# A change to a kernel

A Trainium2 kernel in Tile. Each change is traced through the code before it is run; then its result is given, and at the end why.

## The inputs

From the reference program:

~~~python
D_MODEL = 1024
BATCH = 1
SEQ = 512
DEPTH = 1
DEC_BATCH = 1
DEC_SEQ = 256
PAST_LEN = 128
D_FF = 2816
D_SSM = D_MODEL // 2
SSM_GROUP = 16
N_SSM_GROUPS = D_SSM // SSM_GROUP
SSM_STATE = 64
N_HEADS = 8
QK_NOPE = 64
QK_ROPE = 32
V_HEAD = 64
D_ATTN = N_HEADS * V_HEAD
Q_RANK = (3 * D_MODEL) // 8
KV_RANK = D_MODEL // 4
D_IN = D_SSM + Q_RANK + KV_RANK + QK_ROPE
D_MIX = D_SSM + D_ATTN
Q_BLOCK = 128
ROPE_THETA = 10000.0
EPS = 1e-6
DT_MIN = 1e-3
DT_MAX = 1e-1
kernel_name = 'hybrid_s5_mla_macaron_encoder'
F32 = jnp.float32
_first_inputs = setup_inputs
_narrow_inputs = setup_inputs
~~~

The reference program's inputs, by name, type and shape:

~~~text
x_prompt: float32 [1, 512, 1024]
x_sample: float32 [1, 256, 1024]
g_ffn1_pre: float32 [1, 1024]
w_ffn1_gate: float32 [1, 1024, 2816]
w_ffn1_up: float32 [1, 1024, 2816]
w_ffn1_down: float32 [1, 2816, 1024]
g_ffn1_post: float32 [1, 1024]
g_mix_pre: float32 [1, 1024]
w_in: float32 [1, 1024, 1184]
lam_re_fwd: float32 [1, 32, 64]
lam_im_fwd: float32 [1, 32, 64]
log_dt_fwd: float32 [1, 32]
b_re_fwd: float32 [1, 32, 64, 16]
b_im_fwd: float32 [1, 32, 64, 16]
c_re_fwd: float32 [1, 32, 16, 64]
c_im_fwd: float32 [1, 32, 16, 64]
lam_re_bwd: float32 [1, 32, 64]
lam_im_bwd: float32 [1, 32, 64]
log_dt_bwd: float32 [1, 32]
b_re_bwd: float32 [1, 32, 64, 16]
b_im_bwd: float32 [1, 32, 64, 16]
c_re_bwd: float32 [1, 32, 16, 64]
c_im_bwd: float32 [1, 32, 16, 64]
d_skip: float32 [1, 512]
w_glu: float32 [1, 512, 512]
b_glu: float32 [1, 512]
g_ssm_out: float32 [1, 512]
g_q: float32 [1, 384]
w_uq: float32 [1, 384, 768]
g_kv: float32 [1, 256]
w_ukv: float32 [1, 256, 1024]
g_att_out: float32 [1, 512]
w_out: float32 [1, 1024, 1024]
g_mix_post: float32 [1, 1024]
g_ffn2_pre: float32 [1, 1024]
w_ffn2_gate: float32 [1, 1024, 2816]
w_ffn2_up: float32 [1, 1024, 2816]
w_ffn2_down: float32 [1, 2816, 1024]
g_ffn2_post: float32 [1, 1024]
~~~

## The kernel

This version passes the check below. Parts that the changes do not touch are left out, as marked.

~~~python
from itertools import chain
from contextlib import ExitStack, contextmanager, nullcontext
import numpy as np
import concourse.bass as bass
import concourse.tile as tile
from concourse import mybir
F32 = mybir.dt.float32
F32R = mybir.dt.float32r
AF = mybir.ActivationFunctionType
ALU = mybir.AluOpType
AX = mybir.AxisListType
PSUM = bass.MemoryType.PSUM
D = 1024
DFF = 2816
NT = 768
NJ = 8
EPS = 1e-6
NTILE = NT // 128
NPAIR = DFF // 256
HALF = NT // 2
RUNS = [(64 * j, 64 * j + 64, 0, j) for j in range(NJ)] + [(512 + 32 * j, 544 + 32 * j, 1, j) for j in range(NJ)]
SEQ = (slice(0, 512), slice(512, 768))
def half(i):
    return slice(HALF * i, HALF * i + HALF)
PACE = (2.0, 0.3)
KPACE = 1.1
BACK = 27
WOUT = (35, 36, 37, 38)
AHEAD = 3
ENGINES = {str(getattr(mybir.EngineType, n)) for n in ("PE", "DVE", "Activation", "Pool")}
class Kernel:
    N6, N4, N2 = 20, 15, 6
    def __init__(self, tc, A, outs):
        self.tc, self.nc, self.A, self.outs = tc, tc.nc, A, outs
        self.credit, self.latest = 0, {}
        self.turns, self.free = [0, 0], False
    def s6(self, name, shape, dtype=F32):
        return self.pool.tile([128, *shape], dtype, tag="s6", name=name, bufs=self.N6)
    def w4(self, name, shape, dtype=F32R):
        return self.pool.tile([128, *shape], dtype, tag="w4", name=name, bufs=self.N4)
    def t2(self, name, shape, dtype=F32):
        return self.pool.tile([128, *shape], dtype, tag="t2", name=name, bufs=self.N2)
    def load(self, src, shape, name="raw", tile=None):
        t = (tile or self.w4)(name, shape, F32)
        self.loaded = self.nc.sync.dma_start(t, src)
        return t
    def late(self, dst, src):
        order = mybir.DependencyInfo(mybir.DependencyClass.NoSync, mybir.DependencyReason.DATA)
        i = self.nc.sync.dma_start(dst, src)
        self.tc.add_manual_dep(i.ins, self.loaded.ins.name, order, reason="late")
    def big(self, name, shape):
        return self.pool.tile([128, *shape], F32, tag="a24", name=name, bufs=1)
    def bank(self, tag, shape, name):
        return self.ps.tile(shape, F32, tag=tag, name=name, bufs={"gu": 4, "dn": 2, "bg": 2}[tag])
    def gu(self, shape, name="ps"):
        self.turns[0] += 1
        return self.bank("bg" if self.free and self.turns[0] % 5 == 0 else "gu", shape, name)
    def dn(self, shape, name="ps"):
        self.turns[1] += 1
        return self.bank("bg" if self.free and self.turns[1] % 3 == 0 else "dn", shape, name)
    def bg(self, shape, name="ps"):
        return self.bank("bg", shape, name)
    def split(self, hi, lo, src, eng=None):
        self.nc.scalar.copy(hi, src)
        (eng or self.nc.vector).tensor_tensor(lo, src, hi.bitcast(F32), op=ALU.subtract)
    def opnd(self, src, eng=None):
        t = self.w4("w", [2, 4, 128])
        self.split(t[:, 0], t[:, 1], src, eng)
        return t[:, 0], t[:, 1]
    def wrow(self, src):
        h, l = (self.w4("w", [1024]) for _ in range(2))
        self.split(h, l, src)
        return h, l
    def prod(self, ps, A, B, start, stop):
        for k in range(4):
            first = start and k == 0
            self.nc.tensor.matmul(ps, A[0][:, k, :], B[0][:, k, :], start=first, stop=False, skip_group_check=True)
            self.nc.tensor.matmul(ps, A[0][:, k, :], B[1][:, k, :], start=False, stop=False, skip_group_check=True)
            self.nc.tensor.matmul(ps, A[1][:, k, :], B[0][:, k, :], start=False, stop=stop and k == 3, skip_group_check=True)
    def chain(self, ps, pairs):
        for i, (lh, ll, rh, rl) in enumerate(pairs):
            last = i == len(pairs) - 1
            self.nc.tensor.matmul(ps, lh, rh, start=i == 0, stop=False)
            self.nc.tensor.matmul(ps, lh, rl, start=False, stop=False)
            self.nc.tensor.matmul(ps, ll, rh, start=False, stop=last)
    def runs(self, x, t, drams):
        which, n, j0 = (0, 2, 2 * t) if t < 4 else (1, 4, 4 * t - 16)
        rows, k = drams[which][0].rearrange("(k j) d -> j k d", j=NJ), 128 // n
        return [(rows[j0 + i], x[k * i : k * i + k]) for i in range(n)]
    def load_x(self, x, t, drams):
        for src, dst in self.runs(x, t, drams):
            self.nc.sync.dma_start(dst, src)
    def store_x(self, drams, x, t, ch):
        for dst, src in self.runs(x, t, drams):
            self.nc.sync.dma_start(dst[:, ch], src)
    def bcast(self, t, name):
        self.nc.sync.dma_start(t, self.A[name][0, :].partition_broadcast(128))
        return t
    def rms_factor(self, ss, n):
        nc = self.nc
        r = self.small.tile([128, 1], F32, tag="r", name="r", bufs=4)
        if len(ss) > 1:
            nc.gpsimd.tensor_tensor(ss[0], ss[0], ss[1], op=ALU.add)
        nc.gpsimd.tensor_scalar(r, ss[0], 1.0 / n, EPS, op0=ALU.mult, op1=ALU.add)
        nc.gpsimd.tensor_tensor(r, r, self.mhalf, op=ALU.pow)
        return r
    def sumsq(self, src, junk):
        ss = self.small.tile([128, 1], F32, tag="ss", name="ss", bufs=4)
        self.nc.scalar.activation(junk, src, AF.Square, accum_out=ss)
        return ss
    def rms_cols(self, S, n, name):
        nc = self.nc
        ps = self.dn([128, 8], "ps_r")
        for t in range(NTILE):
            nc.tensor.matmul(ps[:, t : t + 1], S[:, 128 * t : 128 * t + 128], self.ones, start=True, stop=True)
        r = self.small.tile([128, NTILE], F32, name=name)
        nc.vector.tensor_scalar(r, ps[:, :NTILE], 1.0 / n, EPS, op0=ALU.mult, op1=ALU.add)
        nc.gpsimd.tensor_tensor(r, r, self.mhalf.broadcast_to([128, NTILE]), op=ALU.pow)
        return r
    def normed(self, xn, x, g, spare):
        r = self.rms_factor([self.sumsq(x, spare)], D)
        self.nc.vector.scalar_tensor_tensor(xn, x, r, g, op0=ALU.mult, op1=ALU.mult)
    def turn(self, xn, t, bl, bank=None):
        nh, c = t // 3, slice(128 * (t % 3), 128 * (t % 3) + 128)
        banks = []
        for kh in range(2):
            if (kh, nh) not in bl["B"]:
                bl["B"][kh, nh] = tuple(self.s6(f"B{kh}{nh}{z}", [4, HALF], F32R) for z in "hl")
            banks.append((bank or self.dn)([128, 4, 128], "ps_t"))
            for k in range(4):
                self.nc.tensor.transpose(banks[kh][:, k, :], xn[:, (4 * kh + k) * 128 : (4 * kh + k + 1) * 128], self.ident)
        def done():
            for kh, ps in enumerate(banks):
                hi, lo = bl["B"][kh, nh]
                self.split(hi[:, :, c], lo[:, :, c], ps)
        return done
    def rows(self, acc, produce, g_post, residual, store, g_pre=None, bl=None):
        X, Y, last = {}, {}, NTILE - 1
        stt, pool = self.nc.vector.scalar_tensor_tensor, self.nc.gpsimd
        for s in range(NTILE + (0 if bl is None else 4)):
            t, u = s - 1, s - 2 if bl is not None else -1
            turning = -1 if bl is None else s - 3 if s <= NTILE else s - 4 if s > NTILE + 1 else -1
            with self.in_order():
                if s < NTILE:
# ... lines 145 to 153 left out
                if turning >= 0:
                    turned = self.turn(Y.pop(turning), turning, bl)
                if 0 <= t < NTILE:
                    stt(Y[t], acc[:, t, :], r_t, g_post, op0=ALU.mult, op1=ALU.mult)
                    pool.tensor_tensor(X[t], X[t], Y[t], op=ALU.add)
                    store(X[t], t, slice(0, D))
                if 0 <= u < NTILE:
                    stt(Y[u], X[u], r_u, g_pre, op0=ALU.mult, op1=ALU.mult)
                if turning >= 0:
                    turned()
                if s < NTILE:
                    done()
                    done = produce(s, 1)
                    if bl is None and s == last:
                        ss = []
                        for h in range(2):
                            ch = slice(512 * h, 512 * h + 512)
                            if h:
                                done()
                            Y[h] = self.s6("y", [512])
                            ss.append(self.sumsq(acc[:, s, ch], Y[h]))
                        r = self.rms_factor(ss, D)
                        for h, eng in enumerate((pool, self.nc.vector)):
                            ch = slice(512 * h, 512 * h + 512)
                            stt(Y[h], acc[:, s, ch], r, g_post[:, ch], op0=ALU.mult, op1=ALU.mult)
                            eng.tensor_tensor(X[s][:, ch], X[s][:, ch], Y[h], op=ALU.add)
# ... lines 180 to 184 left out
    def in_order(self):
        traced = self.nc.cur_bb.bb.instructions
        n = len(traced)
        yield
        order = mybir.DependencyInfo(mybir.DependencyClass.NoSync, mybir.DependencyReason.DATA)
        for i in traced[n:]:
            e = str(i.engine)
            if e in ENGINES:
                if self.latest.get(e):
                    self.tc.add_manual_dep(i, self.latest[e], order, reason="in order")
                self.latest[e] = i.name
    def combos(self, bl, out):
        def whole(kh, nh, eng):
            f = self.s6(f"F{kh}{nh}", [4, HALF])
            hi, lo = bl["B"][kh, nh]
            eng.tensor_tensor(f, hi.bitcast(F32), lo.bitcast(F32), op=ALU.add)
            return f
        def parts(name, src, eng):
            out[name] = h, l = tuple(self.s6(name + z, [4, HALF], F32R) for z in "hl")
            self.nc.scalar.copy(h, src)
            eng.tensor_tensor(l, src, h.bitcast(F32), op=ALU.subtract)
# ... lines 206 to 226 left out
    def group(self, last, calls):
        for n, call in enumerate(calls):
            i = call()
            if n == 0 and last is not None:
                order = mybir.DependencyInfo(mybir.DependencyClass.NoSync, mybir.DependencyReason.DATA)
                self.tc.add_manual_dep(i.ins, last.ins.name, order, reason="one group at a time in a bank")
        return i
    def behind(self, steps, count=1):
        traced = self.nc.cur_bb.bb.instructions
        n = len(traced)
        last = {}
        for i in traced[max(0, n - 400) :]:
            last[str(i.engine)] = i.name
        self.credit += count
        while self.credit >= 1:
            self.credit -= 1
            next(steps, None)
        order = mybir.DependencyInfo(mybir.DependencyClass.NoSync, mybir.DependencyReason.DATA)
        for i in traced[n:]:
            if str(i.engine) in last:
                self.tc.add_manual_dep(i, last[str(i.engine)], order, reason="background")
    def ffn(self, bl, wnames, way_out, n_plain, feed, lead, background=iter(()), read=lambda nh: None):
        nc, A = self.nc, self.A
        tt, stt = nc.vector.tensor_tensor, nc.vector.scalar_tensor_tensor
        wv = {m: A[n][0].rearrange("(h k p) f -> h p k f", h=2, p=128) for m, n in zip("gu", wnames)}
        wd = A[wnames[2]][0]
        B = bl["B"]
# ... lines 254 to 256 left out
        def load_m(m, q, tile=None):
            raws[m, q] = [self.load(wv[m][kh][:, :, 256 * q : 256 * q + 256], [4, 256], tile=tile) for kh in range(2)]
        def load_d(q):
            for f in (2 * q, 2 * q + 1):
                raws["d", f] = self.load(wd[128 * f : 128 * f + 128, :], [D])
        def cut(raw, i):
            return raw[:, :, 128 * i : 128 * i + 128]
        def gate_done(hs, i, nh, ps):
            nc.scalar.activation(hs[:, i, half(nh)], ps, AF.Silu)
        def up_done(hs, q, i, nh, ps):
            s = hs[:, i, half(nh)]
            tt(s, s, ps, op=ALU.mult)
            if (2 * q + i) not in hid:
                hid[2 * q + i] = self.s6("hid", [2, NT], F32R)
            h = hid[2 * q + i]
            self.split(h[:, 0, half(nh)], h[:, 1, half(nh)], s)
        def plain(q):
            ops = {}
            def get(m, i):
                ops[m, i] = [self.opnd(cut(raws[m, q][kh], i), start if m == "g" and q == 0 else None) for kh in range(2)]
# ... lines 277 to 350 left out
        def row_of(qs):
# ... lines 352 to 356 left out
            acc = state["acc"]
            def product(t, dh, bank):
                c, sl = slice(128 * t, 128 * t + 128), slice(512 * dh, 512 * dh + 512)
                ps = bank([128, 512], "ps_d")
                self.chain(ps, [(hid[f][:, 0, c], hid[f][:, 1, c], w[0][:, sl], w[1][:, sl]) for f, w in zip(fs, ws)])
                def done():
                    if first:
                        nc.scalar.copy(acc[:, t, sl], ps)
                    else:
                        tt(acc[:, t, sl], acc[:, t, sl], ps, op=ALU.add)
                return done
            return acc, product
        def down(q, side=background):
            product = row_of([q])[1]
            for t in range(NTILE):
                for dh in range(2):
                    product(t, dh, self.dn)()
                    if side is background:
                        self.behind(side, PACE[1])
                if side is not background:
                    next(side, None)
        read(0)
        load_m("g", 0)
        T, Q = {}, NPAIR - 1
        for q in range(NPAIR):
# ... lines 382 to 398 left out
            U = self.s6("U", [2, 2, HALF])
# ... lines 400 to 409 left out
        for _ in background:
            pass
        acc, product = row_of([Q - 1, Q])
        return way_out(acc, lambda t, dh: product(t, dh, lambda *a: self.bank("gu", *a)))
    def exp(self, new, x):
        nc = self.nc
        y, c = new("e_y"), new("e_c")
        nc.gpsimd.tensor_tensor(y, self.euler.broadcast_to([128, 32]), x, op=ALU.pow)
        e32 = float(np.float32(np.e))
        nc.vector.tensor_scalar(c, x, -(float(np.log(np.float64(e32))) - 1.0), 1.0, op0=ALU.mult, op1=ALU.add)
        nc.vector.tensor_tensor(y, y, c, op=ALU.mult)
        return y
    def cmul(self, t, o, a, b, eng):
        eng.tensor_tensor(t, a[1], b[1], op=ALU.mult)
        eng.tensor_tensor(o[0], a[0], b[0], op=ALU.mult)
        eng.tensor_tensor(o[0], o[0], t, op=ALU.subtract)
        eng.tensor_tensor(t, a[0], b[1], op=ALU.mult)
        eng.tensor_tensor(o[1], a[1], b[0], op=ALU.mult)
        eng.tensor_tensor(o[1], o[1], t, op=ALU.add)
    def ssm_setup(self):
        nc, A = self.nc, self.A
        dirs = (("fwd", slice(0, 64)), ("bwd", slice(64, 128)))
        dma = nc.sync.dma_start
        tt, ts, stt = nc.vector.tensor_tensor, nc.vector.tensor_scalar, nc.vector.scalar_tensor_tensor
        sm = self.s6("ssm_s", [48, 32])
        used = [0]
        def new(_, k=1):
            used[0] += k
            v = sm[:, used[0] - k : used[0], :]
            return v[:, 0, :] if k == 1 else v
        tA, tC = self.s6("ssm_a", [1536]), self.s6("ssm_c", [1088])
        Bm = tA[:, :1024].rearrange("p (g r c) -> p g r c", r=2, g=32)
        QW = [z.rearrange("p (g r i) -> p g r i", g=32, r=2) for z in (tA[:, 1024:], self.t2("ssm_q", [512]))]
        PW = tC[:, :576].rearrange("p (r m g) -> p r m g", r=2, g=32)
        q = [tC[:, 576 + 256 * x : 832 + 256 * x].rearrange("p (i g) -> p i g", i=8) for x in range(2)]
        nat = self.t2("lam_nat", [2, 128])
        ldt = new("ldt")
        for d, s in dirs:
            for ri, p in enumerate(("re", "im")):
                dma(nat[:32, ri, s], A[f"lam_{p}_{d}"][0])
                dma(Bm[s, :, ri, :], A[f"b_{p}_{d}"][0].rearrange("g p c -> p g c"))
            dma(ldt[s, :], A[f"log_dt_{d}"][0, :].partition_broadcast(64))
        for _ in range(4):
            yield
        ps = self.bg([128, 2, 32], "ps_lam")
        for ri in range(2):
            nc.tensor.transpose(ps[:, ri, :], nat[:32, ri, :], self.ident[:32, :32])
        lre, lim = new("lre"), new("lim")
        nc.vector.tensor_copy(lre, ps[:, 0, :])
# ... lines 459 to 463 left out
        tt(ar, lre, dt, op=ALU.mult)
        tt(ai, lim, dt, op=ALU.mult)
        E = self.exp(new, ar)
# ... lines 467 to 471 left out
        ts(n, n, -magic, None, op0=ALU.add)
        left, first = 2 * np.pi, True
        for bits in (8, 8, 8, 24):
            e = 2.0 ** (bits - 1 - np.floor(np.log2(left)))
            c = np.floor(left * e) / e
            stt(r, n, -float(c), ai if first else r, op0=ALU.mult, op1=ALU.add)
            left, first = left - c, False
        lim_pi = float(np.nextafter(np.float32(np.pi), np.float32(0)))
        ts(r, r, lim_pi, -lim_pi, op0=ALU.min, op1=ALU.max)
# ... lines 481 to 484 left out
        tt(cs, cs, cs, op=ALU.mult)
# ... lines 486 to 493 left out
        tt(den, lre, lre, op=ALU.mult)
        tt(t0, lim, lim, op=ALU.mult)
        tt(den, den, t0, op=ALU.add)
        nc.vector.reciprocal(den, den)
        tt(fr, nr, lre, op=ALU.mult)
        tt(t0, ni, lim, op=ALU.mult)
        tt(fr, fr, t0, op=ALU.add)
        tt(fr, fr, den, op=ALU.mult)
        tt(fi, ni, lre, op=ALU.mult)
        tt(t0, nr, lim, op=ALU.mult)
        tt(fi, fi, t0, op=ALU.subtract)
        tt(fi, fi, den, op=ALU.mult)
# ... lines 506 to 516 left out
        yield
        for h, order in ((slice(0, 64), slice(None, None, -1)), (slice(64, 128), slice(None))):
            for r in range(2):
                for x, sign in ((0, 1.0), (1, 2.0 * r - 1)):
                    ts(QW[x][h, :, r, :].rearrange("p g i -> p i g"), q[x][h, order, :], sign, None, op0=ALU.mult)
        yield
        tB, tD = self.s6("ssm_b", [2, 528]), self.s6("ssm_d", [1152])
        fx = new("fx", 4).rearrange("p (x r) g -> p x g r", x=2)
        for r in range(2):
            ts(fx[:, 0, :, r], fr, 1.0, None, op0=ALU.mult)
            ts(fx[:, 1, :, r], fi, 2.0 * r - 1, None, op0=ALU.mult)
        fB, fT = (z.rearrange("p r (g c) -> p g r c", c=16) for z in (tB[:, :, :512], tD[:, :1024].rearrange("p (r x) -> p r x", r=2)))
        spread = [fx[:, x, :, :, None].broadcast_to([128, 32, 2, 16]) for x in range(2)]
        nc.vector.memset(tB[:, :, 512:], 0.0)
        tt(fB, Bm, spread[0], op=ALU.mult)
        tt(fT[:, :, ::-1, :], Bm, spread[1], op=ALU.mult)
        tt(fB, fB, fT, op=ALU.add)
        dma(self.dB, tB)
        yield
        tD = self.s6("ssm_d", [1152])
        PX = [tD[:, 576 * x : 576 * x + 576].rearrange("p (g r i) -> p g r i", g=32, r=2) for x in range(2)]
        for x in range(2):
            for r in range(2):
                sign = -1.0 if x and r else 1.0
                ts(PX[x][0:64, :, r, :].rearrange("p g i -> p i g"), PW[0:64, x], sign, None, op0=ALU.mult)
                ts(PX[x][64:128, :, r, :].rearrange("p g i -> p i g"), PW[64:128, x, ::-1, :], sign, None, op0=ALU.mult)
            yield
        dma(self.dP, tD)
        W = {}
        for b in range(17):
            if b < 16:
                W[b] = self.t2("ssm_w", [512])
                self.product(W[b], self.t2("ssm_t", [512]), Bm, QW, 2 * b, 8)
                yield
            if b:
                ps, w = self.bg([128, 4, 128], "ps_m"), W.pop(b - 1)
                for x in range(4):
                    nc.tensor.transpose(ps[:, x, :], w[:, 128 * x : 128 * x + 128], self.ident)
                stg = self.t2("ssm_stg", [4, 128])
                nc.scalar.copy(stg, ps)
                dma(self.dM[:, 2 * b - 2 : 2 * b].rearrange("p g r n -> p (g r) n"), stg)
                yield
    def product(self, out, tmp, a, b, g0, n):
        tt = self.nc.vector.tensor_tensor
        wide = [128, 4, n, 16]
        a = a[:, g0 : g0 + 2].rearrange("p g r c -> p (g r) c")[:, :, None, :].broadcast_to(wide)
        b0, b1 = (z[:, g0 : g0 + 2].rearrange("p g r i -> p (g r) i")[:, :, :, None].broadcast_to(wide) for z in b)
        to = lambda z: z.rearrange("p (x i c) -> p x i c", x=4, c=16)
        tt(to(out), a, b0, op=ALU.mult)
        tt(tmp.rearrange("p (g r n) -> p g r n", g=2, r=2)[:, :, ::-1, :], a, b1, op=ALU.mult)
        tt(out, out, tmp, op=ALU.add)
    def ssm_back(self):
        nc, A = self.nc, self.A
        dma = nc.sync.dma_start
        tt, stt = nc.vector.tensor_tensor, nc.vector.scalar_tensor_tensor
        tB, tD = self.s6("ssm_b", [1024]), self.s6("ssm_d", [1152])
        CT = tB.rearrange("p (g r c) -> p g r c", r=2, g=32)
        PX = [tD[:, 576 * x : 576 * x + 576].rearrange("p (g r i) -> p g r i", g=32, r=2) for x in range(2)]
        dma(tD, self.dP)
        craw = self.s6("craw", [2, 4, 128])
        for ri, p in enumerate(("re", "im")):
            for d, s in (("fwd", slice(0, 64)), ("bwd", slice(64, 128))):
                dma(craw[:, ri, :, s], A[f"c_{p}_{d}"][0].rearrange("(b g) c p -> (g c) b p", b=4))
        dsk = self.small.tile([64, 16], F32, name="dsk")
        nc.gpsimd.memset(dsk, 0.0)
        for q_ in range(2):
            dma(dsk[32 * q_ : 32 * q_ + 16, :], A["d_skip"][0].rearrange("(b q c) -> q c b", q=2, c=16)[q_])
        mask = self.small.tile([64, 16], F32, name="mask")
        dma(mask, A["c_mask"])
        yield
        for ri in range(2):
            ps = self.bg([128, 4, 128], "ps_c")
            for b in range(4):
                nc.tensor.transpose(ps[:, b, :], craw[:, ri, b, :], self.ident)
            nc.scalar.copy(CT[:, :, ri, :], ps.rearrange("p b (g c) -> p (b g) c", c=16))
        yield
        def matrices(b):
            t = self.s6("ssm_w", [1488])
            v = {"b": b, "CL": t[:, :576].rearrange("p (g r i c) -> p g r i c", g=2, r=2, c=16),
                 "fB": t[:, 1152:1248].rearrange("p (r x) -> p r x", r=2), "KF": t[:64, 1248:1488]}
            dma(v["fB"], self.dB[:, :, 32 * b : 32 * b + 48])
            self.product(t[:, :576], t[:, 576:1152], CT, PX, 2 * b, 9)
            return v
        def outputs(v):
            for s, i0 in ((slice(0, 64), 1), (slice(64, 128), 0)):
                dma(self.dO[s, 2 * v["b"] : 2 * v["b"] + 2].rearrange("p g r n -> p (g r) n"),
                    v["CL"][s, :, :, i0 : i0 + 8, :].rearrange("p g r i c -> p (g r) (i c)"))
        def kernels(v, d):
            s, i0 = ((slice(0, 64), 0), (slice(64, 128), 1))[d]
            b, fB, CL, KF = (v[z] for z in ("b", "fB", "CL", "KF"))
            ps = self.bg([64, 128], "ps_k")
            for g in range(2):
                for x in range(2):
                    nc.tensor.matmul(ps[32 * g : 32 * g + 32, :], fB[s, x, 16 * g : 16 * g + 32],
                                     CL[s, g, x, i0 : i0 + 8, :].rearrange("p i c -> p (i c)"), start=x == 0, stop=x == 1)
            if d == 0:
                nc.scalar.copy(KF[:, 112:240], ps)
                stt(KF[:, 112:128], mask, dsk[:, b : b + 1], KF[:, 112:128], op0=ALU.mult, op1=ALU.add)
            else:
                nc.scalar.copy(KF[:, 0:112], ps[:, 0:112])
                tt(KF[:, 112:128], KF[:, 112:128], ps[:, 112:128], op=ALU.add)
                dma(self.dK[64 * b : 64 * b + 64, :], KF)
        ready = []
        for b in range(17):
            if b < 16:
                ready.append(matrices(b))
            if b:
                v = ready.pop(0)
                outputs(v)
                kernels(v, 0)
                kernels(v, 1)
            yield
    def chunks(self, dram):
        return [(k0, dram[:, a:b].rearrange("(g c) (j k) -> j c g k", c=16, j=NJ)) for k0, a, b in ((0, 0, 512), (64, 512, 768))]
    def mix(self, bl, before):
        nc, A = self.nc, self.A
        tt, ts, stt = nc.vector.tensor_tensor, nc.vector.tensor_scalar, nc.vector.scalar_tensor_tensor
        B = bl["B"]
        w_in = A["w_in"][0].rearrange("(h k p) f -> h p k f", h=2, p=128)
        tok = lambda t: slice(128 * t, 128 * t + 128)
        def columns(c0, n, tile=self.w4):
            raw = [self.load(w_in[kh][:, :, c0 : c0 + 128 * n], [4, 128 * n], tile=tile) for kh in range(2)]
            return ([self.opnd(raw[kh][:, :, 128 * i : 128 * i + 128]) for kh in range(2)] for i in range(n))
        def from_h(op, i, nh, done):
            ps = self.gu([128, HALF])
            for kh in range(2):
                self.prod(ps, op[kh], B[kh, nh], kh == 0, kh == 1)
            done(i, nh, ps)
        uT = [self.s6("uT", [2, NT]) for _ in range(2)]
        U = [self.s6("U", [16, 96]) for _ in range(2)]
        def u_done(i, nh, ps):
            u = uT[i // 2][:, i % 2, half(nh)]
            nc.scalar.copy(u, ps)
            nc.sync.dma_start(self.dU[128 * i : 128 * i + 128, half(nh)], u)
            if i % 2:
                gb = i // 2
                for k0, src in self.chunks(self.dU[256 * gb : 256 * gb + 256, :]):
                    for j in (range(6) if nh == 0 else range(6, 8)) if k0 == 0 else range(8 * nh):
                        q = nc.sync
                        q.dma_start(U[gb][16 * j : 16 * j + 16, :, k0 : k0 + src.shape[3]], src[j])
        cols = columns(0, 2)
        w_u = [next(cols)]
        next(before)
        w_u += [next(cols)]
        more = columns(256, 2, self.s6)
        for i in range(4):
            next(before, None)
            with self.in_order():
                from_h(w_u[i], i, 0, u_done)
                if i < 2:
                    w_u += [next(more)]
        for i in range(4):
            from_h(w_u[i], i, 1, u_done)
        back = self.ssm_back()
        w_q = [*columns(512, 2), *columns(768, 1)]
        XS = self.big("XS", [2, 32, 96])
        for b in range(8):
            raw = self.load(self.dM[:, 4 * b : 4 * b + 4], [4, 2, 128])
            for h in range(2):
                g0 = 4 * b + 2 * h
                ps = self.dn([128, 2, 2, 96], "ps_x")
                for g in range(2):
                    for x in range(2):
                        nc.tensor.matmul(ps[:, g, x, :], raw[:, 2 * h + g, x, :], U[(g0 + g) // 16][:, (g0 + g) % 16, :], start=True, stop=True)
                o = XS[:, :, g0 : g0 + 2, :].rearrange("p r g s -> p g r s")
                nc.scalar.copy(o[0:64, :, :, 1:96], ps[0:64, :, :, 0:95])
                nc.vector.tensor_copy(o[64:128, :, :, 1:64], ps[64:128, :, :, 63:0:-1])
                nc.scalar.copy(o[64:128, :, :, 65:96], ps[64:128, :, :, 95:64:-1])
        nc.gpsimd.memset(XS[:, :, :, 0:65:64], 0.0)
        def recurrence():
            L, step = self.lam8, nc.gpsimd.tensor_tensor
            for s in range(2, 64):
                n = 2 if s < 32 else 1
                cut = lambda v: XS[:, :, :, v : v + 65 : 64] if n == 2 else XS[:, :, :, v : v + 1]
                prev, cur = cut(s - 1), cut(s)
                a, b = (self.small.tile([128, 2, 32, n], F32, tag=z, name=z, bufs=2) for z in ("rec_a", "rec_b"))
                step(a, prev, L[:, 0:1, :, None].broadcast_to([128, 2, 32, n]), op=ALU.mult)
                step(b, prev[:, ::-1], L[:, 1:3, :, None].broadcast_to([128, 2, 32, n]), op=ALU.mult)
                step(a, a, cur, op=ALU.add)
                step(cur, a, b, op=ALU.add)
                yield
        rec = recurrence()
        def steps(n):
            for _ in range(n):
                next(rec, None)
        gq = self.small.tile([128, 3], F32, name="gq")
        self.late(gq, A["g_q"][0].rearrange("(t p) -> p t", p=128))
        qcT = [self.s6("qcT", [2, NT], F32R) for _ in range(3)]
        Sq = self.s6("Sq", [2, NT])
        def q_done(i, nh, ps):
            g, h = gq[:, i : i + 1], half(nh)
            nc.scalar.activation(qcT[i][:, 0, h], ps, AF.Copy, scale=g)
            stt(qcT[i][:, 1, h], ps, g, qcT[i][:, 0, h].bitcast(F32), op0=ALU.mult, op1=ALU.subtract)
            s = 1 if i else 0
            nc.scalar.activation(Sq[:, s, h], ps, AF.Square)
            if s:
                nc.gpsimd.tensor_tensor(Sq[:, 0, h], Sq[:, 0, h], Sq[:, 1, h], op=ALU.add)
            steps(2)
        for nh in range(2):
            for i in range(3):
                from_h(w_q[i], i, nh, q_done)
                self.behind(back, KPACE)
        wk = []
        for k0, n in ((0, 3), (3, 3), (6, 2)):
            raw = self.load(A["w_in"][0].rearrange("(k p) f -> p k f", p=128)[:, k0 : k0 + n, 896:1184], [n, 288])
            h, l = (self.w4("w", [n, 288]) for _ in range(2))
            self.split(h, l, raw)
            wk += [(h[:, i, :], l[:, i, :]) for i in range(n)]
        kvT = [self.s6("kvT", [2, NT], F32R) for _ in range(2)]
        g_kv = self.w4("g_kv", [256], F32)
        self.bcast(g_kv, "g_kv")
        rk = self.w4("ropek", [6, 64], F32)
        nc.sync.dma_start(rk, A["c_ropek"])
        kpe = self.small.tile([128, 6, 32], F32, name="kpe")
        two = lambda z: z.rearrange("p (s x) -> p s x", s=2)
        for t in range(NTILE):
            c = tok(t % 3)
            ps = self.gu([128, 288], "ps_kv")
            self.chain(ps, [(*(z[:, k % 4, c] for z in B[k // 4, t // 3]), *wk[k]) for k in range(8)])
            kv = self.t2("kv", [288])
            r = self.rms_factor([self.sumsq(ps[:, :256], kv[:, :256])], 256)
            stt(kv[:, :256], ps[:, :256], r, g_kv, op0=ALU.mult, op1=ALU.mult)
            tt(kpe[:, t, :], ps[:, 256:], rk[:, t, :32], op=ALU.mult)
            tt(two(kv[:, 256:]), two(ps[:, 256:])[:, ::-1, :], two(rk[:, t, 32:]), op=ALU.mult)
            tt(kpe[:, t, :], kpe[:, t, :], kv[:, 256:], op=ALU.add)
            pt = self.dn([128, 2, 128], "ps_t")
            for x in range(2):
                nc.tensor.transpose(pt[:, x, :], kv[:, 128 * x : 128 * x + 128], self.ident)
                nc.scalar.copy(kvT[x][:, 0, tok(t)], pt[:, x, :])
                tt(kvT[x][:, 1, tok(t)], pt[:, x, :], kvT[x][:, 0, tok(t)].bitcast(F32), op=ALU.subtract)
            self.behind(back, KPACE)
            steps(1)
        rq = self.rms_cols(Sq[:, 0, :], 384, "rq")
        nrq = self.small.tile([128, 6], F32, name="nrq")
# ... lines 751 to 753 left out
        for k in range(3):
            raw = self.load(A["w_uq"][0, 128 * k : 128 * k + 128, :].rearrange("p (h d) -> p h d", h=8), [8, 96])
            h, l = (self.w4("w", [768]) for _ in range(2))
            self.split(*(z[:, :512].rearrange("p (h d) -> p h d", h=8) for z in (h, l)), raw[:, :, :64])
            self.split(*(z[:, 512:].rearrange("p (s h x) -> p s h x", s=2, h=8) for z in (h, l)),
                       raw[:, :, 64:].rearrange("p h (s x) -> p s h x", s=2))
            wq.append((h, l))
        def proj(w, cols, act, done):
            for nh in range(2):
                ps = self.gu([128, HALF])
                self.chain(ps, [(w[k][0][:, cols], w[k][1][:, cols], act[k][:, 0, half(nh)], act[k][:, 1, half(nh)]) for k in range(len(w))])
                done(half(nh), ps)
# ... lines 766 to 769 left out
        for x in range(2):
            def turned(h, ps):
                for y in range(2):
                    tt(rot[x ^ y][:, x, h], ps, ropeq[y][:, h], op=ALU.mult)
            proj(wq, slice(512 + 128 * x, 640 + 128 * x), qcT, turned)
            self.behind(back, 2 * KPACE)
            steps(1)
        for x, op in enumerate((ALU.subtract, ALU.add)):
            r = rot[x][:, 0, :]
            nc.gpsimd.tensor_tensor(r, r, rot[x][:, 1, :], op=op)
            for h in range(8):
                nc.sync.dma_start(qT[h // 2][64 + 16 * x : 80 + 16 * x, h % 2, :], r[16 * h : 16 * h + 16])
        def two_heads(T):
            def done(h, ps):
                nc.scalar.copy(T[0:64, 0, h], ps[0:64])
                nc.scalar.copy(T[0:64, 1, h], ps[64:128])
            return done
        for p in range(4):
            proj(wq, slice(128 * p, 128 * p + 128), qcT, two_heads(qT[p]))
            self.behind(back, 2 * KPACE)
            steps(1)
        wkv = []
        for k in range(2):
            raw = self.load(A["w_ukv"][0, 128 * k : 128 * k + 128, :], [1024])
            h, l = (self.w4("w", [1024]) for _ in range(2))
            by = lambda z: z.rearrange("p (w h d) -> p h w d", w=2, h=8)
            self.split(by(h), by(l), raw.rearrange("p (h w d) -> p h w d", h=8, w=2))
            wkv.append((h, l))
        for nh in range(2):
            pt = self.dn([32, HALF], "ps_kr")
            for i in range(3):
                nc.tensor.transpose(pt[:, tok(i)], kpe[:, 3 * nh + i, :], self.ident)
            for p in range(4):
                nc.scalar.copy(kT[p][64:96, :, half(nh)], pt[:, None, :].broadcast_to([32, 2, HALF]))
        for p in range(4):
            proj(wkv, slice(128 * p, 128 * p + 128), kvT, two_heads(kT[p]))
            steps(1)
        v = [self.s6("v", [3, 512]) for _ in range(2)]
        for t in range(NTILE):
            ps = self.gu([128, 512], "ps_v")
            self.chain(ps, [(kvT[k][:, 0, tok(t)], kvT[k][:, 1, tok(t)], wkv[k][0][:, 512:], wkv[k][1][:, 512:]) for k in range(2)])
            nc.scalar.copy(v[t // 3][:, t % 3, :], ps)
            steps(1)
        for _ in back:
            pass
        kf = self.dK.rearrange("(g q) x -> g q x", q=32)
        Ts, MO = {}, {}
        def fetch(b):
            if b % 2 == 0 and b < 8:
                T = Ts[b // 2] = self.w4("T", [8, 128], F32)
                for i in range(8):
                    o = (7 - i) * 16
                    nc.sync.dma_start(T[16 * i : 16 * i + 16], kf[4 * b : 4 * b + 8, 0:16, o : o + 128].rearrange("g c x -> c g x"))
            if b < 8:
                MO[b] = self.load(self.dO[:, 4 * b : 4 * b + 4], [4, 2, 128])
        cols = {}
        for nm in ("g_ssm_out", "b_glu"):
            cols[nm] = self.small.tile([128, 4], F32, name=nm)
            self.late(cols[nm], A[nm][0].rearrange("(t p) -> p t", p=128))
        self.tc.keep_in_program_order(nc.gpsimd.tensor_scalar(cols["g_ssm_out"], cols["g_ssm_out"], 0.25, None, op0=ALU.mult))
        self.tc.keep_in_program_order(nc.gpsimd.tensor_scalar(cols["b_glu"], cols["b_glu"], 0.5, None, op0=ALU.mult))
        g_att = self.small.tile([128, 512], F32, name="g_att")
        self.late(g_att, A["g_att_out"][0, :].partition_broadcast(128))
        ohl = [[self.s6("ohl", [4, HALF], F32R) for _ in range(2)] for _ in range(2)]
        ra = self.small.tile([128, NTILE], F32, name="ra")
        flip = [0]
        def evac(dst, src):
            flip[0] += 1
            (nc.scalar.copy if flip[0] % 2 else nc.vector.tensor_copy)(dst, src)
        def scores(u):
            t, n, h0, keys = u["t"], u["n"], u["h0"], SEQ[u["t"] // 4]
            ps = self.bank("gu", [128, n, 512 // n], "ps_s")
            for e in range(n):
                h = h0 + e
                nc.tensor.matmul(ps[:, e, :], qT[h // 2][0:96, h % 2, tok(t)], kT[h // 2][0:96, h % 2, keys], start=True, stop=True)
            P = self.t2("P", [n, 512 // n])
            m, nb = (self.small.tile([128, n], F32, tag=z, name=z, bufs=4) for z in ("mx", "nb"))
            nc.vector.tensor_reduce(m, ps, axis=AX.X, op=ALU.max)
            ts(nb, m, nrq[:, t : t + 1], None, op0=ALU.mult)
            if h0 == 0:
                sums[t] = self.small.tile([128, 8], F32, tag="rs_att", name="rs_att", bufs=2)
# ... lines 851 to 854 left out
        def turn(u):
            pt = self.dn([128, 4, 128], "ps_t")
            for k in range(4):
                nc.tensor.transpose(pt[:, k, :], u["P"][:, tok(k)], self.ident)
            u["PT"] = self.w4("PT", [4, 128], F32)
            evac(u["PT"], pt)
        def weigh(u):
            t, n, h0 = u["t"], u["n"], u["h0"]
            keys = range(4) if t < 4 else range(4, 6)
            if h0 == 0:
                po[t] = self.bg([128, 8, 64], "ps_o")
            for e in range(n):
                h = h0 + e
                last[0] = self.group(last[0] if h else None, [
                    lambda i=i, kt=kt: nc.tensor.matmul(po[t][:, h, :], u["PT"][:, e * len(keys) + i, :],
                                                        v[kt // 3][:, kt % 3, 64 * h : 64 * h + 64], start=i == 0, stop=i == len(keys) - 1)
                    for i, kt in enumerate(keys)])
            if h0 + n == 8:
                rs = sums[t]
                nc.vector.reciprocal(rs, rs)
                o = self.w4("o", [8, 64], F32)
                tt(o, po[t], rs[:, :, None].broadcast_to([128, 8, 64]), op=ALU.mult)
                r = self.rms_factor([self.sumsq(o, po[t])], 512)
# ... lines 878 to 880 left out
        def finish(u):
            t, n, h0 = u["t"], u["n"], u["h0"]
            if h0 + n == 8:
                pt = self.dn([128, 4, 128], "ps_t")
                for k in range(4):
                    nc.tensor.transpose(pt[:, k, :], po[t][:, tok(k)], self.ident)
                self.split(*(z[:, :, tok(t % 3)] for z in ohl[t // 3]), pt)
        sums, po, last = {}, {}, [None]
        units = [{"t": t, "n": 1, "h0": h} for t in range(4) for h in range(8)]
        units += [{"t": t, "n": 2, "h0": h} for t in (4, 5) for h in range(0, 8, 2)]
        def attend():
            stages = ((scores, 0), (turn, 2), (weigh, 3), (finish, 6))
            for i in range(len(units) + stages[-1][1]):
                for f, lag in stages:
                    if 0 <= i - lag < len(units):
                        f(units[i - lag])
                yield
        def ssm_out():
            for b in range(AHEAD):
                fetch(b)
            for gb in range(2):
                for x in range(2):
                    s = slice(16 * gb, 16 * gb + 16)
                    rev = self.s6("rev", [16, 96])
                    nc.scalar.copy(rev[64:128, :, 0:64], XS[64:128, x, s, 63::-1])
                    nc.scalar.copy(rev[64:128, :, 64:96], XS[64:128, x, s, 95:63:-1])
                    nc.vector.tensor_copy(XS[64:128, x, s, :], rev[64:128])
                    yield
            for b in range(8):
# ... lines 910 to 913 left out
                for g in range(4):
                    ops = [(Ts[b // 2][:, 4 * (b % 2) + g, :], U[b // 4][:, (g0 + g) % 16, :])]
                    ops += [(MO[b][:, g, x, :], XS[:, x, g0 + g, :]) for x in range(2)]
                    before = self.group(before, [
                        lambda n=n, op=op: nc.tensor.matmul(ps[:, g, :], *op, start=n == 0, stop=n == 2) for n, op in enumerate(ops)])
                if b % 4 == 0:
                    yy = self.s6("yy", [16, 96])
                x1 = yy[:, 4 * (b % 4) : 4 * (b % 4) + 4, :]
                x2 = self.t2("gt", [4, 96])
                nc.scalar.copy(x1, ps)
                nc.scalar.activation(x2, ps, AF.Square)
                nc.gpsimd.tensor_scalar(x2, x2, 0.044715, 1.0, op0=ALU.mult, op1=ALU.add)
                tt(x2, x2, x1, op=ALU.mult)
                nc.scalar.activation(x2, x2, AF.Tanh, scale=float(np.sqrt(2 / np.pi)))
                stt(x1, x2, 1.0, x1, op0=ALU.add, op1=ALU.mult)
                if b % 4 == 3:
                    dst = self.dY[16 * g0 - 192 : 16 * g0 + 64, :].rearrange("(g c) (j k) -> j c g k", c=16, j=NJ)
# ... lines 931 to 933 left out
        way_back, wo = ssm_out(), []
        for i, _ in enumerate(attend()):
            steps(1)
            if i == BACK - 1:
# ... lines 938 to 943 left out
    def w_out(self, r0, n=4):
        return [self.wrow(self.load(self.A["w_out"][0, r0 + 128 * k : r0 + 128 * k + 128, :], [D])) for k in range(n)]
    def mix_out(self, ohl, ra, cols, wo, res, out_x2, bl):
        nc, A = self.nc, self.A
        tt, ts, stt = nc.vector.tensor_tensor, nc.vector.tensor_scalar, nc.vector.scalar_tensor_tensor
        tok = lambda t: slice(128 * t, 128 * t + 128)
        m = self.big("m", [NTILE, D])
        def proj(vs, ws, dh):
            ps = self.bank("gu", [128, 512], "ps_o")
            c = slice(512 * dh, 512 * dh + 512)
            self.chain(ps, [(*vs[k], ws[k][0][:, c], ws[k][1][:, c]) for k in range(4)])
            return c, ps
# ... lines 956 to 994 left out
        g_mix, g_pre = (self.bcast(self.w4("g", [D], F32), n) for n in ("g_mix_post", "g_ffn2_pre"))
        def product(t, dh):
            c, ps = proj([[vhl[k][:, i, tok(t)] for i in range(2)] for k in range(4)], wo, dh)
            if not rs:
                rs.append(self.rms_cols(Sv[:, 0, :], 512, "rs"))
            return lambda: stt(m[:, t, c], ps, rs[0][:, t : t + 1], m[:, t, c], op0=ALU.mult, op1=ALU.add)
        return self.rows(m, product, g_mix, lambda x, t: nc.sync.dma_start(x, res[tok(t), :]),
                         lambda x, t, ch: nc.sync.dma_start(out_x2[tok(t), ch], x), g_pre, bl)
    def run(self):
# ... lines 1004 to 1006 left out
        self.dM, self.dO = dr("dM", [128, 32, 2, 128]), dr("dO", [128, 32, 2, 128])
        self.dB, self.dP = dr("dB", [128, 2, 528]), dr("dP", [128, 1152])
        self.dK, self.dU, self.dY = dr("dK", [1024, 240]), dr("dU", [512, NT]), dr("dY", [512, NT])
        with ExitStack() as st:
            self.small = st.enter_context(tc.tile_pool(name="small", bufs=1))
            self.pool = st.enter_context(tc.tile_pool(name="pool", bufs=1))
            self.ps = st.enter_context(tc.tile_pool(name="ps", bufs=1, space=PSUM))
            const = lambda name, shape: self.small.tile([128, *shape], F32, name=name)
# ... lines 1015 to 1018 left out
            X = A["x_prompt"], A["x_sample"]
            tok = lambda t: slice(128 * t, 128 * t + 128)
            gain = lambda name: self.bcast(self.w4("g", [D], F32), name)
            def half_gain(name):
                g = gain(name)
                nc.gpsimd.tensor_scalar(g, g, 0.5, None, op0=ALU.mult)
                return g
            bl1, bl2, bl3 = ({"B": {}} for _ in range(3))
            xs, g1 = [], []
            def read(nh):
                for t in range(3 * nh, 3 * nh + 3):
                    xs.append(self.s6("x", [D]))
                    self.load_x(xs[t], t, X)
                    if t == 0:
                        g1.append(gain("g_ffn1_pre"))
                        nc.sync.dma_start(self.ident, A["c_ident"])
            def feed():
                def step(*fs):
                    with self.in_order():
                        for f, t in fs:
                            if f:
                                self.turn(xs[t], t, bl1, self.gu)()
                            else:
                                self.normed(xs[t], xs[t], g1[0], self.w4("squares", [D], F32))
# ... lines 1043 to 1046 left out
                for fs in (((0, 4),), ((1, 3), (0, 5)), ((1, 4),), ((1, 5),)):
                    step(*fs)
                    yield
            def out1(acc, product):
                g_post, g_pre = half_gain("g_ffn1_post"), gain("g_mix_pre")
                return self.rows(acc, product, g_post, lambda x, t: self.load_x(x, t, X),
                                 lambda x, t, ch: nc.sync.dma_start(x1D[tok(t), ch], x), g_pre, bl2)
            def out2(acc, product):
                return self.rows(acc, product, half_gain("g_ffn2_post"), lambda x, t: nc.sync.dma_start(x, x2D[tok(t), :]),
                                 lambda x, t, ch: self.store_x(self.outs, x, t, ch))
# ... lines 1057 to 1062 left out
INS = ['x_prompt', 'x_sample', 'g_ffn1_pre', 'w_ffn1_gate', 'w_ffn1_up', 'w_ffn1_down', 'g_ffn1_post',
# ... lines 1064 to 1067 left out
OUTS = [(1, 512, 1024), (1, 256, 1024)]
def constants():
# ... lines 1070 to 1077 left out
    mask = np.zeros((64, 16), np.float32)
    for q in range(2):
        mask[32 * q + np.arange(16), np.arange(16)] = 1
    return {
        "c_ident": np.eye(128, dtype=np.float32),
        "c_ropeq": np.ascontiguousarray(np.stack([np.tile(cos.T, (8, 1)), np.tile(sin.T, (8, 1))], 1)),
# ... lines 1084 to 1086 left out
def build(nc, shapes):
    args = {n: nc.dram_tensor(f"in_{n}", s, F32, kind="ExternalInput").ap() for n, s in shapes.items()}
    outs = [nc.dram_tensor(f"out_{i}", s, F32, kind="ExternalOutput").ap() for i, s in enumerate(OUTS)]
    with tile.TileContext(nc, schedule_with_timeline_sim=True) as tc:
        Kernel(tc, args, outs).run()
def kernel(**inputs):
    import concourse.bacc as bacc
    from concourse.bass_utils import run_bass_kernel_spmd
    arrays = {n: np.ascontiguousarray(inputs[n]) for n in INS}
    arrays.update(constants())
    nc = bacc.Bacc("TRN2", target_bir_lowering=False, num_devices=1, dynamic_dma_scratch_size=1024)
    build(nc, {n: a.shape for n, a in arrays.items()})
    r = run_bass_kernel_spmd(nc, [{f"in_{n}": a for n, a in arrays.items()}], core_ids=[0])
    return tuple(r.results[0][f"out_{i}"] for i in range(len(OUTS)))
~~~

## The check

Each version is built for the chip and then run in the instruction-level simulator with its race detector on. The run must end, and the outputs must be finite and agree with the reference within bounds. A version can fail by a data race, a semaphore race, a deadlock, NaN or inf, wrong values, a read of memory that it has not written, or a refusal by the build. The simulator fills memory that was never written with NaN and refuses most reads of bytes that still belong to an earlier tile. Tile gives a tile its slot at its first write; tiles of one tag take their slots in the order in which the code first writes them, while other ready work may be reordered; a deadlock over slots is found when the kernel is built. The race detector takes semaphore waits and drains, with what follows from them, as order. Queue order serves between TensorE's matmuls and transposes, except in the row-tile case below; on another engine it does not order a compute instruction's write after an earlier compute instruction's read, whatever the distance. It also counts as data races, when nothing orders them, two engines on one PSUM bank and 32-partition quadrant, reads included; two matmuls from different row tiles of one tiling mode into one bank and quadrant; and two Pool instructions in which different Q7 cores both read or both write the same 16 partitions, the cores being counted from each operand's start partition. A wait on an engine's compute instruction covers its earlier compute instructions. Most reads of SBUF or PSUM bytes last written under another tensor's name are refused, padding included.

## Change 1, to the kernel above

~~~diff
--- before.py
+++ after.py
@@ -23,7 +23,7 @@
 def half(i):
     return slice(HALF * i, HALF * i + HALF)
 PACE = (2.0, 0.3)
-KPACE = 1.1
+KPACE = 1.3
 BACK = 27
 WOUT = (35, 36, 37, 38)
 AHEAD = 3
@@ -554,7 +554,7 @@
                     nc.tensor.transpose(ps[:, x, :], w[:, 128 * x : 128 * x + 128], self.ident)
                 stg = self.t2("ssm_stg", [4, 128])
                 nc.scalar.copy(stg, ps)
-                dma(self.dM[:, 2 * b - 2 : 2 * b].rearrange("p g r n -> p (g r) n"), stg)
+                nc.scalar.dma_start(self.dM[:, 2 * b - 2 : 2 * b].rearrange("p g r n -> p (g r) n"), stg)
                 yield
     def product(self, out, tmp, a, b, g0, n):
         tt = self.nc.vector.tensor_tensor
@@ -569,9 +569,10 @@
         nc, A = self.nc, self.A
         dma = nc.sync.dma_start
         tt, stt = nc.vector.tensor_tensor, nc.vector.scalar_tensor_tensor
-        tB, tD = self.s6("ssm_b", [1024]), self.s6("ssm_d", [1152])
-        CT = tB.rearrange("p (g r c) -> p g r c", r=2, g=32)
+        CT = self.w4("ssm_ct", [1024], F32).rearrange("p (g r c) -> p g r c", r=2, g=32)
+        fB, tD = self.s6("ssm_b", [2, 528]), self.s6("ssm_d", [1152])
         PX = [tD[:, 576 * x : 576 * x + 576].rearrange("p (g r i) -> p g r i", g=32, r=2) for x in range(2)]
+        dma(fB, self.dB)
         dma(tD, self.dP)
         craw = self.s6("craw", [2, 4, 128])
         for ri, p in enumerate(("re", "im")):
@@ -590,41 +591,35 @@
                 nc.tensor.transpose(ps[:, b, :], craw[:, ri, b, :], self.ident)
             nc.scalar.copy(CT[:, :, ri, :], ps.rearrange("p b (g c) -> p (b g) c", c=16))
         yield
+        CL, PS = {}, {}
         def matrices(b):
-            t = self.s6("ssm_w", [1488])
-            v = {"b": b, "CL": t[:, :576].rearrange("p (g r i c) -> p g r i c", g=2, r=2, c=16),
-                 "fB": t[:, 1152:1248].rearrange("p (r x) -> p r x", r=2), "KF": t[:64, 1248:1488]}
-            dma(v["fB"], self.dB[:, :, 32 * b : 32 * b + 48])
-            self.product(t[:, :576], t[:, 576:1152], CT, PX, 2 * b, 9)
-            return v
-        def outputs(v):
-            for s, i0 in ((slice(0, 64), 1), (slice(64, 128), 0)):
-                dma(self.dO[s, 2 * v["b"] : 2 * v["b"] + 2].rearrange("p g r n -> p (g r) n"),
-                    v["CL"][s, :, :, i0 : i0 + 8, :].rearrange("p g r i c -> p (g r) (i c)"))
-        def kernels(v, d):
-            s, i0 = ((slice(0, 64), 0), (slice(64, 128), 1))[d]
-            b, fB, CL, KF = (v[z] for z in ("b", "fB", "CL", "KF"))
-            ps = self.bg([64, 128], "ps_k")
-            for g in range(2):
+            if b % 2 == 0:
+                w = self.s6("ssm_w", [2, 576])
                 for x in range(2):
-                    nc.tensor.matmul(ps[32 * g : 32 * g + 32, :], fB[s, x, 16 * g : 16 * g + 32],
-                                     CL[s, g, x, i0 : i0 + 8, :].rearrange("p i c -> p (i c)"), start=x == 0, stop=x == 1)
-            if d == 0:
-                nc.scalar.copy(KF[:, 112:240], ps)
-                stt(KF[:, 112:128], mask, dsk[:, b : b + 1], KF[:, 112:128], op0=ALU.mult, op1=ALU.add)
-            else:
-                nc.scalar.copy(KF[:, 0:112], ps[:, 0:112])
-                tt(KF[:, 112:128], KF[:, 112:128], ps[:, 112:128], op=ALU.add)
-                dma(self.dK[64 * b : 64 * b + 64, :], KF)
-        ready = []
-        for b in range(17):
-            if b < 16:
-                ready.append(matrices(b))
-            if b:
-                v = ready.pop(0)
-                outputs(v)
-                kernels(v, 0)
-                kernels(v, 1)
+                    CL[b + x] = w[:, x]
+            self.product(CL[b], self.w4("ssm_t", [576], F32), CT, PX, 2 * b, 9)
+            CL[b] = CL[b].rearrange("p (g r i c) -> p g r i c", g=2, r=2, c=16)
+        def kernels(b):
+            PS[b] = self.bg([64, 2, 128], "ps_k")
+            for d, (s, i0, o0) in enumerate(((slice(0, 64), 0, 1), (slice(64, 128), 1, 0))):
+                for g in range(2):
+                    for x in range(2):
+                        nc.tensor.matmul(PS[b][32 * g : 32 * g + 32, d], fB[s, x, 32 * b + 16 * g : 32 * b + 16 * g + 32],
+                                         CL[b][s, g, x, i0 : i0 + 8, :].rearrange("p i c -> p (i c)"), start=x == 0, stop=x == 1)
+                dma(self.dO[s, 2 * b : 2 * b + 2].rearrange("p g r n -> p (g r) n"),
+                    CL[b][s, :, :, o0 : o0 + 8, :].rearrange("p g r i c -> p (g r) (i c)"))
+            del CL[b]
+        def together(b):
+            ps, KF = PS.pop(b), self.t2("ssm_kf", [240])[0:64]
+            nc.scalar.copy(KF[:, 128:240], ps[:, 0, 16:128])
+            nc.scalar.copy(KF[:, 0:112], ps[:, 1, 0:112])
+            stt(KF[:, 112:128], mask, dsk[:, b : b + 1], ps[:, 0, 0:16], op0=ALU.mult, op1=ALU.add)
+            tt(KF[:, 112:128], KF[:, 112:128], ps[:, 1, 112:128], op=ALU.add)
+            dma(self.dK[64 * b : 64 * b + 64, :], KF)
+        for i in range(16 + 2):
+            for f, lag in ((matrices, 0), (kernels, 1), (together, 2)):
+                if 0 <= i - lag < 16:
+                    f(i - lag)
             yield
     def chunks(self, dram):
         return [(k0, dram[:, a:b].rearrange("(g c) (j k) -> j c g k", c=16, j=NJ)) for k0, a, b in ((0, 0, 512), (64, 512, 768))]
@@ -665,9 +660,10 @@
                 from_h(w_u[i], i, 0, u_done)
                 if i < 2:
                     w_u += [next(more)]
+        back = self.ssm_back()
         for i in range(4):
             from_h(w_u[i], i, 1, u_done)
-        back = self.ssm_back()
+            self.behind(back, KPACE)
         w_q = [*columns(512, 2), *columns(768, 1)]
         XS = self.big("XS", [2, 32, 96])
         for b in range(8):
~~~

### Trace

1. The diff, hunk by hunk.
- H1: `KPACE` 1.1 to 1.3; pace at which `behind` advances `back`.
- H2: the `dM` store in `ssm_setup` moves from the sync queue to the scalar queue; reads `stg` (tag t2).
- H3: `CT` moves from s6 to a w4 tile [128,1024] F32; `fB` becomes one s6 tile [128,2,528], loaded whole from `dB`.
- H4a: `matrices`: one s6 tile [2,576] per two values of b; scratch `ssm_t` in w4 [576].
- H4b: `kernels`: one PSUM tile `bg([64,2,128])` for both d; the `dO` stores move inside.
- H4c: `together`: `KF` in t2 [240], partitions 0:64; reads both halves of the PSUM tile; stores `dK`.
- H4d: pipeline of 18 trips, lags 0, 1, 2.
- H5: `back` is created earlier and advanced during the nh=1 `from_h` loop.

2. H2. A plain F32 SBUF-to-DRAM copy from the scalar queue is a hardware-DGE DMA without cast, so it is legal. `stg` is written by `nc.scalar.copy(stg, ps)` and Tile tracks the DMA's read of it. The later reader `self.load(self.dM[...])` names the same DRAM tile, so the dependency follows the data and not the queue. Closed.

3. H3 sizes and indices.
- `CT` is 1024×4 = 4096 B, the size of existing w4 tiles such as `w4("g",[D],F32)`.
- `fB` is 1056×4 = 4224 B; s6 already holds [4,384] F32 = 6144 B. `ssm_w` is 1152×4 = 4608 B. `ssm_t` is 2304 B and `ssm_kf` 960 B. No slot grows.
- Old slice: `dB[:, :, 32b : 32b+48]`, then `16g : 16g+32`. New slice: `32b+16g : 32b+16g+32`. These are the same columns. For b=0, g=0: 0:32. For b=7, g=1: 240:272. For b=15, g=1: 496:528, inside 528.
- Columns 512:528 were zeroed by `memset(tB[:, :, 512:], 0.0)` before `dma(self.dB, tB)`, and `dma(fB, self.dB)` writes all of `fB`. No unwritten read here.

4. H4a. `CL[b+x] = w[:, x]` at even b sets b and b+1. `product` writes all 576 elements (4×9×16) of `CL[b]`, then the entry is rearranged. At odd b the entry is still the flat view, as `product` needs. `del CL[b]` comes one trip later. The scratch is written whole before `tt(out, out, tmp)`. Shapes agree with the old `t[:, :576]` and `t[:, 576:1152]`.

5. H4b, the PSUM tile. `[64,2,128]` F32 is 1024 B per partition, padded to one bank. d=0 takes bytes 0:512 and d=1 bytes 512:1024 of the same bank. The matmuls for one b, in code order:
- d=0, g=0, x=0,1: operands `fB[0:64]`, `CL[0:64]`; output partitions 0:32.
- d=0, g=1, x=0,1: operands on 0:64; output partitions 32:64.
- d=1, g=0, x=0,1: operands `fB[64:128]`, `CL[64:128]`; output partitions 0:32.
- d=1, g=1, x=0,1: operands on 64:128; output partitions 32:64.

The Trainium skill, "TensorE: Matmul & The Clock Gate", states that the row of the tile position comes from the operands' start partition and the column from the output's start partition. So d=0 runs on row tile 0 and d=1 on row tile 64, all with K=64 and M=32, one tiling mode. Quadrant 0 of the bank is written by (d=0,g=0) and (d=1,g=0). Quadrant 1 is written by (d=0,g=1) and (d=1,g=1).

6. Does anything order d=0 before d=1?
- In the old code each `kernels(v, d)` call made its own `ps = self.bg([64,128])`. The two row tiles therefore had separate tiles, in different banks or ordered by the release of the slot. That separation is removed.
- The two d write disjoint columns, so no byte-level write-after-write links them. Both are TensorE instructions, and Tile gives a same-bank pair of those queue order only.
- The instruction between them in the code is `dma(self.dO[0:64...], CL[b][...])`. It reads `CL` only and does not touch PSUM or wait on TensorE.
- The d=1 matmuls wait for `fB` (a DMA from `dB`), for `CL[b]` (VectorE `product(b)`), and for the bg slot. The d=0 matmuls of the same b need the same things. The slot release depends on the readers of an earlier bg tile, which follow earlier matmuls, never d=0 of this b.
- `self.group` is not used here, and its edge is `NoSync` in any case. `behind` adds `NoSync` edges to earlier instructions only.
- The Trainium skill, "PSUM — Partial Sum Buffer", states that different row tiles may not access one bank at the same time, that software must synchronise them, and that two such writes into one bank and quadrant raise the collision error. The check gives no credit to queue order across row tiles of one tiling mode in one bank and quadrant.

Finding: at b=0, (d=0,g=0) and (d=1,g=0) write quadrant 0 of one bank from different row tiles with no semaphore between them. The same holds for every b up to 15.

7. Written-bits. (d=1,g,x=0) has `start=True` and clears the bits of quadrant g for the whole bank. If the d=0 group has finished at x=1, its data stay and only bits are lost; no later matmul adds to those columns. In code order the values are right. A check on groups in one bank is possible, but each group is closed by `stop=x == 1` before the next opens in that quadrant.

8. H4c. Old result: `KF[112:240]` = forward 0:128, plus mask·dsk on 112:128, plus backward 112:128; `KF[0:112]` = backward 0:112. New result: `KF[128:240]` = `ps[:,0,16:128]`, `KF[0:112]` = `ps[:,1,0:112]`, `KF[112:128]` = mask·dsk + `ps[:,0,0:16]` + `ps[:,1,112:128]`. The sums are equal and all 240 columns are written before the `dK` store. Each VectorE instruction has one PSUM tensor input. ScalarE and VectorE read the same bank; these are two engines on one tile, which Tile serialises. `mask`, `dsk` and `KF` all start at partition 0.

9. H4d, bg slots (bufs 2). Trip i writes `PS[i-1]`, then reads `PS[i-2]`: two live tiles. Trip 3 writes `PS[2]`, which needs the slot of `PS[0]`, read in trip 2. That fits with no spare slot. If `self.free` is set, `gu` and `dn` also draw bg tiles between yields. Such a tile comes after `PS[i-1]` and takes the slot of `PS[i-2]`, whose readers are already in the code. Then `PS[i]` needs that tile's slot, whose evacuation precedes it. No cycle shows. The line setting `self.free` is left out.

10. H1 and H5, slots and pace. `back` has 2+18 = 20 yields. The first loop gives 4×1.3 = 5.2 credits, the q loop 7.8 and the kv loop 7.8, 20.8 in all, so it ends about at the kv loop; `for _ in back` drains any rest. `CT` now holds one of 15 w4 slots through that span. At the earliest point w4 holds four `w_u` pairs (8), `CT` and one `ssm_t`: 10. With `w_q` it holds 6 operands, raws, `CT` and scratch, again under 15. In s6: 8 B tiles, `uT` 2, `U` 2, `fB`, `tD`, `craw` or up to 2 `ssm_w`, then `qcT` 3, `Sq` 1 and `kvT` 2 after `uT` is released. That is about 20 of 20 in the kv loop, against a similar count before (`tB`, `tD`, two `ssm_w`). What `before` still holds is left out in `run` and `rows`.

11. Weighing. The row-tile conflict of step 6 is present on every schedule, from b=0 on, and no printed line closes it. A slot deadlock at build would come earlier, but steps 9 and 10 show only tightness, not a cycle. Values and coverage hold. The forecast is a data race on the `ps_k` bank.

Verdict before the run: it fails with a data race (chance of passing: 7 in 100).

### Result

The version failed with a data race.

~~~text
PsumBankConflict: PSUM bank conflict (core 0): PE WRITE(ps_k_5200) and the earlier PE WRITE(ps_k_5200) both use PSUM bank 5, partitions 0-31, and nothing orders them: the earlier instruction is PE instruction #3028 and engine PE is only synchronized with PE instructions through #3014. PSUM collision: two Tensor Engine matmuls from different row tiles (stationary operands at SBUF partitions 0 and 64, tiling mode 64x32) write the same PSUM bank quadrant (partitions 0-31 and 0-31) without ordering. The PE array runs different row tiles of one tiling mode concurrently; on trn2 this is NRT error 1004 (PSUM_COLLISION) at 4 or more fp32 columns per matmul and silently wrong sums at 1-2 columns.
Prior Instruction I-5202 :  PE Matmult out=[dt.float32@ps_k_5200_set:[[256, 32], [1, 128]]] in=[dt.float32@ssm_w_5164_set+144:[[1152, 64], [1, 128]], dt.float32@ssm_b_5100_set+528:[[1056, 64], [1, 32]]] start_tensor_calc=False stop_tensor_calc=True tile_size=(64, 32) tile_position=(0, 0) 
Current Instruction I-5206 :  PE Matmult out=[dt.float32@ps_k_5200_set+128:[[256, 32], [1, 128]]] in=[dt.float32@ssm_w_5164_set+73744:[[1152, 64], [1, 128]], dt.float32@ssm_b_5100_set+67584:[[1056, 64], [1, 32]]] start_tensor_calc=True stop_tensor_calc=False tile_size=(64, 32) tile_position=(64, 0) 
~~~

## Trying a fix

Step 6 found this fault. I-5202 is the last d=0, g=0 matmul of b=0 and I-5206 the first d=1, g=0 one: row tiles 0 and 64, both in bank 5, partitions 0-31, of `ps_k_5200`. PE instruction #3028 is past the synchronized #3014. Each d needs its own bank.

~~~diff
--- before.py
+++ after.py
@@ -601,9 +601,9 @@
             CL[b] = CL[b].rearrange("p (g r i c) -> p g r i c", g=2, r=2, c=16)
         def kernels(b):
-            PS[b] = self.bg([64, 2, 128], "ps_k")
+            PS[b] = [self.bg([64, 128], "ps_k") for _ in range(2)]
             for d, (s, i0, o0) in enumerate(((slice(0, 64), 0, 1), (slice(64, 128), 1, 0))):
                 for g in range(2):
                     for x in range(2):
-                        nc.tensor.matmul(PS[b][32 * g : 32 * g + 32, d], fB[s, x, 32 * b + 16 * g : 32 * b + 16 * g + 32],
+                        nc.tensor.matmul(PS[b][d][32 * g : 32 * g + 32, :], fB[s, x, 32 * b + 16 * g : 32 * b + 16 * g + 32],
                                          CL[b][s, g, x, i0 : i0 + 8, :].rearrange("p i c -> p (i c)"), start=x == 0, stop=x == 1)
                 dma(self.dO[s, 2 * b : 2 * b + 2].rearrange("p g r n -> p (g r) n"),
@@ -612,11 +612,11 @@
         def together(b):
             ps, KF = PS.pop(b), self.t2("ssm_kf", [240])[0:64]
-            nc.scalar.copy(KF[:, 128:240], ps[:, 0, 16:128])
-            nc.scalar.copy(KF[:, 0:112], ps[:, 1, 0:112])
-            stt(KF[:, 112:128], mask, dsk[:, b : b + 1], ps[:, 0, 0:16], op0=ALU.mult, op1=ALU.add)
-            tt(KF[:, 112:128], KF[:, 112:128], ps[:, 1, 112:128], op=ALU.add)
+            nc.scalar.copy(KF[:, 128:240], ps[0][:, 16:128])
+            nc.scalar.copy(KF[:, 0:112], ps[1][:, 0:112])
+            stt(KF[:, 112:128], mask, dsk[:, b : b + 1], ps[0][:, 0:16], op0=ALU.mult, op1=ALU.add)
+            tt(KF[:, 112:128], KF[:, 112:128], ps[1][:, 112:128], op=ALU.add)
             dma(self.dK[64 * b : 64 * b + 64, :], KF)
-        for i in range(16 + 2):
-            for f, lag in ((matrices, 0), (kernels, 1), (together, 2)):
+        for i in range(16 + 1):
+            for f, lag in ((matrices, 0), (kernels, 1), (together, 1)):
                 if 0 <= i - lag < 16:
                     f(i - lag)
~~~

Two live `ps_k` tiles occupy different banks, so the two row tiles no longer share one. The pair fills both `bg` slots; with `together` at lag 1 its readers stand before the next pair and before any foreground tile, so no pair is held across a yield. The trips fall from 18 to 17 and the values are unchanged. The remaining risk is a later race that the first one hid, or tight s6 slots under the altered schedule. Chance of passing: 82 in 100.

The patched version passed the check.

The pass confirms step 6's cause and shows that no second fault stood behind it under this schedule; the patched version was not run on a chip. The patch cures the fault: each d has its own bank. It gives up the one-trip lag between `kernels` and `together`, and the single PSUM tile per b. The lag hunk was not tested alone. Sending d=1 to partitions 64:128 of one tile would also separate the quadrants, untried.

## Why change 1 failed

The Trainium skill, "PSUM — Partial Sum Buffer", gives the rule that decides: matmuls from different row tiles of one tiling mode must not write one bank and 32-partition quadrant at the same time, even in disjoint columns, and software must order them. Before the change, `ps = self.bg([64, 128], "ps_k")` inside each `kernels(v, d)` call kept them apart.

A chip is harmed too: skill page and message agree on error 1004 at 4 or more columns, and these write 128.

The trace in hindsight. Steps 5 and 6 decided it. The counts of step 10 hold: 5.2+7.8+7.8 = 20.8 credits, and "four `w_u` pairs (8)" is 4 columns × 2 `opnd` tiles = 8.

The build and the run of the failing version reached these matmuls, which settles the slot deadlock doubts of steps 9 and 10 and the group-check doubt of step 7 for that version; the patched version passed as well. Steps 9 and 10 rested on left-out lines (`self.free`, `before`).

To carry over. When a change merges PSUM tiles so that several matmul groups share one bank, list each matmul's operand start partition and output quadrant. Two row tiles of one tiling mode that write one bank and quadrant need separate PSUM tiles, different quadrants, or a semaphore wait or an explicit drain between them, even with disjoint columns.
